# Reordering the gated-unit mixing pipeline and splitting the y hi/lo preparation by token half ahead of the output projection

A Trainium2 kernel in raw Bass, reviewed for correctness before it was run.

## The reference

~~~python
import jax, jax.numpy as jnp
from jax import lax
import numpy as np
D_MODEL = 1024
BATCH = 1
SEQ = 1024
DEPTH = 2
N_A_LAYERS = DEPTH // 2
N_B_LAYERS = DEPTH - N_A_LAYERS
CHUNK = 128
SGU_WIDTH = D_MODEL
SGU_GROUPS = 8
SGU_GROUP_DIM = SGU_WIDTH // SGU_GROUPS
HEAD_DIM = 64
N_Q_HEADS = D_MODEL // HEAD_DIM
N_KV_HEADS = 4
Q_PER_KV = N_Q_HEADS // N_KV_HEADS
WINDOW = 128
BLOCK = WINDOW
D_FF = ((8 * D_MODEL // 3 + 255) // 256) * 256
CONV_WIDTH = 3
EPS = 1e-6
kernel_name = "yoco_gmlp_swa_sink_convffn"
def rms_norm(x, g):
    xf = x.astype(jnp.float32)
    y = xf * lax.rsqrt(jnp.mean(xf * xf, axis=-1, keepdims=True) + EPS)
    return (y * g.astype(jnp.float32)).astype(x.dtype)
def alibi_slopes(n_heads):
    h = jnp.arange(1, n_heads + 1, dtype=jnp.float32)
    return jnp.exp2(-8.0 * h / n_heads)
def causal_depthwise_conv(h, w, b):
    c = h.shape[-1]
    y = lax.conv_general_dilated(
        h, w[:, None, :].astype(h.dtype), window_strides=(1,),
        padding=[(CONV_WIDTH - 1, 0)], dimension_numbers=("NWC", "WIO", "NWC"),
        feature_group_count=c)
    return y + b.astype(h.dtype)
def conv_ffn(x, g_norm, w_in, conv_w, conv_b, w_out):
    h = rms_norm(x, g_norm)
    hu = causal_depthwise_conv(h @ w_in, conv_w, conv_b)
    gate, up = jnp.split(hu, 2, axis=-1)
    return (jax.nn.silu(gate) * up) @ w_out
def chunked_sgu(x, g_norm, w_in, g_v, w_s, b_s, w_out):
    b, s, _ = x.shape
    nc = s // CHUNK
    h = rms_norm(x, g_norm)
    z = jax.nn.gelu(h @ w_in, approximate=False)
    u, v = jnp.split(z, 2, axis=-1)
    v = rms_norm(v, g_v).reshape(b, nc, CHUNK, SGU_GROUPS, SGU_GROUP_DIM)
    tril = jnp.tril(jnp.ones((CHUNK, CHUNK), dtype=bool))
    w_causal = jnp.where(tril[None], w_s, 0).astype(v.dtype)
    sv = jnp.einsum("gts,bnsgc->bntgc", w_causal, v) + b_s.T.astype(v.dtype)[None, None, :, :, None]
    y = u.reshape(b, nc, CHUNK, SGU_GROUPS, SGU_GROUP_DIM) * sv
    return y.reshape(b, s, SGU_WIDTH) @ w_out
def to_band(t):
    b, s, hk, hd = t.shape
    blk = t.reshape(b, s // BLOCK, BLOCK, hk, hd)
    prev = jnp.pad(blk[:, :-1], ((0, 0), (1, 0), (0, 0), (0, 0), (0, 0)))
    return jnp.concatenate([prev, blk], axis=2)
def shared_kv(x, g_kv, w_kv, g_k):
    b, s, _ = x.shape
    kv = rms_norm(x, g_kv) @ w_kv
    k, v = jnp.split(kv, 2, axis=-1)
    k = rms_norm(k.reshape(b, s, N_KV_HEADS, HEAD_DIM), g_k)
    v = v.reshape(b, s, N_KV_HEADS, HEAD_DIM)
    return to_band(k), to_band(v)
def swa_sink_attention(x, k_band, v_band, g_norm, w_q, g_q, sinks, w_o):
    b, s, _ = x.shape
    nb = s // BLOCK
    q = (rms_norm(x, g_norm) @ w_q).reshape(b, s, N_Q_HEADS, HEAD_DIM)
    q = rms_norm(q, g_q).reshape(b, nb, BLOCK, N_KV_HEADS, Q_PER_KV, HEAD_DIM)
    logits = jnp.einsum("bntkgd,bnskd->bnkgts", q, k_band).astype(jnp.float32)
    logits = logits * (HEAD_DIM ** -0.5)
    t_idx = jnp.arange(BLOCK)[:, None]
    j_idx = jnp.arange(2 * BLOCK)[None, :]
    dist = t_idx + BLOCK - j_idx
    in_window = (dist >= 0) & (dist < WINDOW)
    first_blk = (jnp.arange(nb) == 0)[:, None, None] & (j_idx < BLOCK)[None]
    mask = in_window[None] & ~first_blk
    slopes = alibi_slopes(N_Q_HEADS).reshape(N_KV_HEADS, Q_PER_KV)
    bias = -slopes[:, :, None, None] * dist.astype(jnp.float32)[None, None]
    logits = jnp.where(mask[None, :, None, None], logits + bias[None, None], -jnp.inf)
    sink = sinks.astype(jnp.float32).reshape(N_KV_HEADS, Q_PER_KV)[None, None, :, :, None, None]
    m = jnp.maximum(jnp.max(logits, axis=-1, keepdims=True), sink)
    p = jnp.exp(logits - m)
    denom = jnp.sum(p, axis=-1, keepdims=True) + jnp.exp(sink - m)
    p = (p / denom).astype(v_band.dtype)
    o = jnp.einsum("bnkgts,bnskd->bntkgd", p, v_band).reshape(b, s, N_Q_HEADS * HEAD_DIM)
    return o @ w_o
def setup_inputs(seed: int = 0) -> dict:
    key = jax.random.key(seed)
    ks = jax.random.split(key, 20)
    def nrm(k, shape, scale):
        return jax.random.normal(k, shape, jnp.float32) * scale
    def gain(k, shape):
        return 1.0 + 0.1 * jax.random.normal(k, shape, jnp.float32)
    qd = N_Q_HEADS * HEAD_DIM
    return {
        "x": nrm(ks[0], (BATCH, SEQ, D_MODEL), 1.0),
        "a_norm": gain(ks[1], (N_A_LAYERS, D_MODEL)),
        "a_w_in": nrm(ks[2], (N_A_LAYERS, D_MODEL, 2 * SGU_WIDTH), D_MODEL ** -0.5),
        "a_v_norm": gain(ks[3], (N_A_LAYERS, SGU_WIDTH)),
        "a_w_s": nrm(ks[4], (N_A_LAYERS, SGU_GROUPS, CHUNK, CHUNK), CHUNK ** -0.5),
        "a_b_s": gain(ks[5], (N_A_LAYERS, SGU_GROUPS, CHUNK)),
        "a_w_out": nrm(ks[6], (N_A_LAYERS, SGU_WIDTH, D_MODEL), SGU_WIDTH ** -0.5),
        "f_norm": gain(ks[7], (DEPTH, D_MODEL)),
        "f_w_in": nrm(ks[8], (DEPTH, D_MODEL, 2 * D_FF), D_MODEL ** -0.5),
        "f_conv_w": nrm(ks[9], (DEPTH, CONV_WIDTH, 2 * D_FF), CONV_WIDTH ** -0.5),
        "f_conv_b": nrm(ks[10], (DEPTH, 2 * D_FF), 0.02),
        "f_w_out": nrm(ks[11], (DEPTH, D_FF, D_MODEL), D_FF ** -0.5),
        "kv_norm": gain(ks[12], (D_MODEL,)),
        "w_kv": nrm(ks[13], (D_MODEL, 2 * N_KV_HEADS * HEAD_DIM), D_MODEL ** -0.5),
        "k_norm": gain(ks[14], (HEAD_DIM,)),
        "b_norm": gain(ks[15], (N_B_LAYERS, D_MODEL)),
        "b_w_q": nrm(ks[16], (N_B_LAYERS, D_MODEL, qd), D_MODEL ** -0.5),
        "b_q_norm": gain(ks[17], (N_B_LAYERS, HEAD_DIM)),
        "b_sinks": nrm(ks[18], (N_B_LAYERS, N_Q_HEADS), 1.0),
        "b_w_o": nrm(ks[19], (N_B_LAYERS, qd, D_MODEL), qd ** -0.5),
    }
def reference(x, a_norm, a_w_in, a_v_norm, a_w_s, a_b_s, a_w_out,
              f_norm, f_w_in, f_conv_w, f_conv_b, f_w_out,
              kv_norm, w_kv, k_norm,
              b_norm, b_w_q, b_q_norm, b_sinks, b_w_o):
    k_band = None
    v_band = None
    for layer in range(DEPTH):
        if layer < N_A_LAYERS:
            i = layer
            x = x + chunked_sgu(x, a_norm[i], a_w_in[i], a_v_norm[i], a_w_s[i], a_b_s[i], a_w_out[i])
        else:
            j = layer - N_A_LAYERS
            x = x + swa_sink_attention(x, k_band, v_band, b_norm[j], b_w_q[j], b_q_norm[j],
                                       b_sinks[j], b_w_o[j])
        x = x + conv_ffn(x, f_norm[layer], f_w_in[layer], f_conv_w[layer], f_conv_b[layer],
                         f_w_out[layer])
        if layer == N_A_LAYERS - 1:
            k_band, v_band = shared_kv(x, kv_norm, w_kv, k_norm)
    return x
_drawn_inputs = setup_inputs
def setup_inputs(seed=0):
    import zlib
    import numpy as np
    out = dict(_drawn_inputs(seed))
    spreads = {}
    factors = {'f_conv_b': 3.245, 'k_norm': 3.597, 'b_norm': 3.514, 'b_q_norm': 3.514, 'b_sinks': 8.0}
    for name, (base, spread) in spreads.items():
        noise = np.random.default_rng([zlib.crc32(name.encode()), seed]).standard_normal(out[name].shape)
        drawn = base * np.exp(spread * noise) if base else spread * noise
        out[name] = __import__('jax').numpy.asarray(drawn.astype(out[name].dtype))
    for name, factor in factors.items():
        out[name] = (out[name] * factor).astype(out[name].dtype)
    return out
~~~

## The kernel before

This version passed the check below.

Parts that the change does not touch are left out, as marked.

~~~python
from contextlib import ExitStack
import concourse.bass as bass
from concourse import mybir
P = 128
D = 1024
T = 1024
KT = D // P
NCH = T // P
HALF = T // 2
HD = 64
NKV = 4
QPK = 4
FF = 2816
FT = FF // P
PAIRS = FT // 2
HB = 1024
RING = 2
EPS = 1e-6
MASKED = 1e30
ALU = mybir.AluOpType
ACT = mybir.ActivationFunctionType
F32 = mybir.dt.float32
F32R = mybir.dt.float32r
AX_X = mybir.AxisListType.X
COL_A_NORM = 0
COL_F_NORM = COL_A_NORM + KT
COL_KV_NORM = COL_F_NORM + 2 * KT
COL_B_NORM = COL_KV_NORM + KT
COL_A_V = COL_B_NORM + KT
COL_QG = COL_A_V + KT
COL_KG = COL_QG + 1
COL_SINK = COL_KG + 1
COL_CONV = COL_SINK + 16
N_PARAM = COL_CONV + 2 * 4 * 2 * FT
R_BANK = ((6, 7), (2, 5), (6, 7), (2, 5))
SPREAD_AT = {0: 0, 1: 2, 3: 4}
LOADS_BEFORE_KV = 4 * KT // 2
ADDED = (0, 14, 30, 44)
OUTS_A = 2 * KT
COLS_A = D // 512
COLS_ALL = (D + 2 * NKV * HD + D) // 512
TILES_A = KT // 2
BANKS_A = OUTS_A // 2
BANKS_B = BANKS_A + NKV * KT
ARENA = 212800
SUB = 4 * P
RING_F = 7
LEAD = 5
QUADS = 2 * PAIRS
STEPS = 7 * PAIRS
PLAIN_W = 8
PLAIN_P = 16
FW_IN = PLAIN_W + 7 * (QUADS - 2)
FW = FW_IN + STEPS
PROD_IN = PLAIN_P + 7 * (QUADS - 2)
PROD_F = PROD_IN + STEPS
COPIES = 8 + 2 * (QUADS - 2)
ADDS = 5 * (QUADS - 2)
LOADS_F = QUADS // 2
B11, B21, T1, T4, B22, T2, T3, B12 = range(8)
SUMS = ("S1", "S2", "S3", "S4")
RAW = {"A11": 0, "A12": 1, "A22": 3}
PRODUCTS = {"P1": ("A11", B11, 0, True), "P6": ("S2", T2, 1, True), "P2": ("A12", B21, 0, False),
            "P7": ("S3", T3, 1, False), "P5": ("S1", T1, 2, True), "P4": ("A22", T4, 1, False),
            "P3": ("S4", B22, 2, False)}
ORDER = ("P1", "P6", "P2", "P7", "P5", "P4", "P3")
STEADY = [(q, p) for q in range(2) for p in ORDER]
PLAIN_BANK = (((0, 1), (6, 7)), ((3, 4), (2, 1)))
PLAIN_AT = {(0, 0, 0): 1, (0, 1, 0): 2, (1, 0, 0): 3, (1, 1, 0): 4, (0, 0, 1): 5, (0, 1, 1): 6, (1, 0, 1): 7, (1, 1, 1): 8}
TOKENS_BESIDE = ((), (), (0,), (1,), (2,), (3,), (4, 5), (6, 7))
TAIL = 6 * PAIRS
BANKS_U, BANKS_V = (0, 1, 6, 7), (2, 3, 4, 5)
A12, A11, A21, A22 = range(4)
OUT_STEPS = ("P2", "P1", "P5", "P6", "P4", "P7", "P3")
OUT_DIRECT = {0: (0, A12), 1: (PAIRS, A11), 4: (2 * PAIRS, A22)}
OUT_SUMMED = {2: 32, 3: 48, 6: 64}
OUT_TARGETS = (((0, 0, 1),), ((0, 0, 1),), ((1, 0, -1), (1, 4, 1)), ((1, 0, 1),), ((0, 4, 1),),
               ((0, 4, -1), (1, 4, -1)), ((1, 0, 1),))
OUT_ADDS = [(s, d, half, first + d, sign) for s in range(7) for d in range(4) for half, first, sign in OUT_TARGETS[s]]
TOKEN_GROUPS = ((0, 4), (4, 8), (8, PAIRS))
PRIOR = (9, 10, 13, 11, 12, 15, 16)
# ... lines 82 to 118 left out
def build(nc, x_t, w_av, w_au, w_ao, w_f_in, w_f_out, w_kv, w_q, w_o, w_s, b_s, params, c_dram, x_dram, out_t):
    ctx = ExitStack()
    with ctx:
        def sem(name):
            return ctx.enter_context(nc.semaphore(name))
        start = (nc.sbuf_base + 31) // 32 * 32
        plan = [0]
        ctx.enter_context(nc.sbuf_tensor("arena", [P, ARENA // 4], F32))
# ... lines 127 to 216 left out
        banks = ctx.enter_context(nc.psum_tensor("banks", [P, 8, HALF], F32))
# ... lines 218 to 270 left out
        out_free = [sem(f"out_free{s}") for s in range(2)]
        vr_root = sem("vr_root")
        vr_rec = sem("vr_rec")
        vf_done = sem("vf_done")
        vn_hi_done = sem("vn_hi_done")
        vn_ready = sem("vn_ready")
        mix_full = sem("mix_full")
        mix_gain = sem("mix_gain")
        mix_free = sem("mix_free")
        ug_done = sem("ug_done")
        y_done = sem("y_done")
        y_hi_done = sem("y_hi_done")
        y_ready = sem("y_ready")
        ws_hi_done = sem("ws_hi_done")
        ws_ready = sem("ws_ready")
        bs_landed = sem("bs_landed")
        kv_copied = sem("kv_copied")
        hsq_done = sem("hsq_done")
        hms_done = sem("hms_done")
# ... lines 290 to 346 left out
        def _(sp):
            use = [Count() for _ in range(RING)]
            def load(slot, src):
                n = use[slot]
                if n.some():
                    sp.wait_ge(w_ready[slot], n.now())
                sp.dma_start(w_raw[:, slot, :], src).then_inc(w_landed[slot], 16)
                n.add()
            sp.dma_start(par[:, :], params).then_inc(par_landed, 16)
            def x_load(half, *ks):
                tok = slice(half * HALF, (half + 1) * HALF)
                for k in ks:
                    sp.dma_start(xT[:, half, k, :], x_t[k * P:(k + 1) * P, tok]).then_inc(x_landed[half][k // 2], 16)
            x_load(0, 0, 1)
            load(0, w_av[0])
# ... lines 362 to 366 left out
            sp.dma_start(bs_bc[:, :, :].rearrange("p g t -> p (g t)"),
                         b_s.rearrange("(a n) -> a n", a=1).broadcast_to([P, HB])).then_inc(bs_landed, 16)
            def looped(first, trips, body, strides):
                with sp.Fori(first, first + trips) as i:
                    for c, st in zip(use, strides):
# ... lines 372 to 383 left out
            def x_save(layer, half):
                for b in range(2):
                    sp.wait_ge(out_free[b], (BANKS_B if layer else BANKS_A) - (0 if half else KT // 2))
                sp.dma_start(x_dram[half].rearrange("p k t -> p (k t)"),
                             xT[:, half, :, :].rearrange("p k t -> p (k t)")).then_inc(x_saved[half], 16)
            def quad(q, src, splits=None):
                if splits is not None:
                    sp.wait_ge(fw_ready, splits)
# ... lines 392 to 657 left out
        def _(act):
            use = [Count() for _ in range(RING)]
            def split(slot, landed=w_landed, by=16):
                act.wait_ge(landed[slot], use[slot].add() * by)
                nc.scalar.activation(w_hi[:, slot, :], w_raw[:, slot, :], ACT.Copy).then_inc(w_hi_done[slot], 1)
            def split_scaled(slot, src=w_raw):
                act.wait_ge(w_scaled[slot], use[slot].add() - LOADS_BEFORE_KV)
                nc.scalar.activation(w_hi[:, slot, :], src[:, slot, :], ACT.Copy).then_inc(w_hi_done[slot], 1)
            def square(norm, half, k):
                j = 7 * half + k - 1
# ... lines 668 to 671 left out
            def root(norm, half):
                c = slice(4 * half, 4 * half + 4)
                act.wait_ge(rec_done, 2 * norm + half + 1)
                nc.scalar.activation(small[:, 2, c], small[:, 3, c], ACT.Sqrt).then_inc(root_done, 1)
            def loop(first, trips, counts, body):
                with act.Fori(first, first + trips) as i:
                    for c, st in counts:
# ... lines 679 to 702 left out
            nc.scalar.activation(wst[:, :, 0, :], ug[:, 0, :].rearrange("p (g t) -> p g t", g=8),
                                 ACT.Copy).then_inc(ws_hi_done, 1)
            cols = [Count(), Count()]
            halves = Count()
# ... lines 707 to 711 left out
            def rows_keep(half):
                act.wait_ge(r_full, half + 1)
                nc.scalar.activation(acc[:, half, :], banks[:, R_BANK[0][half], :], ACT.Copy).then_inc(rows_kept, 1)
            def v_gelu(s, cb):
                for n in range(NCH):
# ... lines 717 to 736 left out
            g_n = Count()
            def vn_upper(n):
                act.wait_ge(vf_done, n)
                nc.scalar.activation(vn_hi[:, :, :], nrm[:, 0, :].rearrange("p (n c) -> p n c", c=P),
                                     ACT.Copy).then_inc(vn_hi_done, 1)
            def gate(s):
                act.wait_ge(tile_full[s], tiles[s].add())
                split(s)
                act.wait_ge(u_scaled[s], tiles[s].now())
                nc.scalar.activation(ug[:, s, :], ug[:, s, :], ACT.Gelu).then_inc(tile_free[s], 1)
            def mixed(g):
                act.wait_ge(mix_full, g_n.add())
                nc.scalar.activation(nrm[:, 1, :].rearrange("p (n t) -> p n t", t=P),
                                     flat(4, 4).rearrange("p (n t) -> p n t", t=2 * P)[:, :, P:2 * P],
                                     ACT.Copy, scale=par[:, bass.ds(g + COL_A_V, 1)]).then_inc(mix_gain, 1)
            vn_upper(1)
            gate(0)
            def u_step(g, s):
                mixed(g)
                vn_upper(g_n.now(1))
                gate(1 - s)
            def u_body(i):
                u_step(i * 2, 0)
                u_step(i * 2 + 1, 1)
            loop(0, 3, [(use[0], 1), (use[1], 1), (tiles[0], 1), (tiles[1], 1), (g_n, 2)], u_body)
            mixed(6)
            vn_upper(8)
            def y_upper(g):
                act.wait_ge(y_done, g + 1)
                nc.scalar.activation(h_hi_a[:, bass.ds(g, 1), :].rearrange("p a (n t) -> p (a n) t", t=P),
                                     v_sb[:, :, bass.ds(g * P, P)], ACT.Copy).then_inc(y_hi_done, 1)
            act.wait_ge(tile_full[1], tiles[1].add())
            y_upper(0)
            y_upper(1)
            split(1)
            mixed(7)
            act.wait_ge(u_scaled[1], tiles[1].now())
            nc.scalar.activation(ug[:, 1, :], ug[:, 1, :], ACT.Gelu).then_inc(tile_free[1], 1)
            with act.Fori(2, KT) as g:
                y_upper(g)
            def block_upper(layer, b):
                act.wait_ge(raw_landed[b // 4], 16 * (LOADS_F * layer + 1))
                if b == 4:
                    act.wait_ge(out_full[1], BANKS_B if layer else BANKS_A)
                nc.scalar.activation(plain_hi[b], raw[b // 4][:, (0, 2, 1, 3)[b % 4], :],
                                     ACT.Copy).then_inc(fw_hi_done, 1)
            def token_upper(layer, t, k):
                f0, u0 = 16 * layer, 16 * layer
                if t in (B11, B21, B12, B22):
                    act.wait_ge(t_scaled, f0 + operand_at(t, k))
                else:
                    act.wait_ge(t_sums, u0 + sum_at(t, k))
                nc.scalar.activation(t_hi[t][:, k, :], t_f32(t, k), ACT.Copy).then_inc(t_hi_done, 1)
            def o_square(i, s, half):
                act.wait_ge(out_free[s], i + (4 * half + 1))
                act.wait_ge(sq_added, i * 2 + (ADDED[1] + 8 * half + s - 1))
                nc.scalar.activation(sqs[:, s, :], xT[:, half, bass.ds(i * 2 + s, 1), :]
                                     .rearrange("p a t -> p (a t)"), ACT.Square).then_inc(sq_done, 1)
            def o_body(i):
                for s in range(2):
                    o_square(i, s, 0)
                    split(s)
            nc.scalar.preload_act_table(ACT.Sqrt)
            loop(0, 4, [(use[0], 1), (use[1], 1)], o_body)
            for dt in range(KT):
                o_square(dt // 2, dt % 2, 1)
                if dt < KT - 2:
                    split(dt % 2)
                if dt == 0:
                    for b in range(4):
                        block_upper(0, b)
                    root(1, 0)
                for k in TOKENS_BESIDE[dt]:
                    token_upper(0, (B11, B21)[k // 4], k % 4)
            def kv_upper(half, k):
# ... lines 812 to 817 left out
                nc.scalar.activation(h_hi_b[:, k, half * HALF:(half + 1) * HALF], xT[:, half, k, :],
                                     ACT.Copy).then_inc(h_hi_done, 1)
            def ffn(layer, norm):
                w0, p0, e0, m0 = FW * layer - 6, PROD_F * layer + 2, ADDS * layer - 10, COPIES * layer + 4
                d0, s0, k0 = FT * layer, 4 * (QUADS - 2) * layer - 8, 2 * QUADS * layer
                p2 = PROD_F * layer + PROD_IN
                conv = COL_CONV + layer * 8 * FT
                def upper(i, n, second=False):
                    q, p = STEADY[n % 14]
                    source = PRODUCTS[p][0]
# ... lines 828 to 833 left out
                    else:
                        act.wait_ge(sums_done, i * 8 + (s0 + 8 * (n // 14) + 4 * q + SUMS.index(source) + 1))
                    nc.scalar.activation(fw_hi[n % RING_F], weight(q, source), ACT.Copy).then_inc(fw_hi_done, 1)
                def plain_copy(q, r, half):
                    act.wait_ge(prod_full, PROD_F * layer + 8 * half + (2 + 2 * q if half else 4 * q) + r + 3)
                    nc.scalar.activation(z_part(q, r, half), banks[:, PLAIN_BANK[q][half][r], :],
                                         ACT.Copy).then_inc(z_copied, 1)
                def copy(i, q, r, product):
                    act.wait_ge(prod_full, product)
                    act.wait_ge(taps_done, i * 4 + (k0 + 2 * q - 2 - r))
                    nc.scalar.activation(z_part(q, r, 0), banks[:, 3 * q, :], ACT.Copy).then_inc(z_copied, 1)
                def tap(i, q, r, plain=False):
                    if plain:
                        act.wait_ge(z_copied, COPIES * layer + PLAIN_AT[q, r, 1])
# ... lines 848 to 856 left out
                    nc.scalar.activation(y_row(q, r), z_row(q, r), ACT.Identity,
                                         bias=par[:, bass.ds(tile + (conv + 6 * FT), 1)],
                                         scale=par[:, bass.ds(tile + (conv + 4 * FT), 1)]).then_inc(tap_first, 1)
                def silu(i, r):
                    act.wait_ge(taps_done, i * 4 + (k0 + 2 - r))
                    nc.scalar.activation(y_row(0, r), y_row(0, r), ACT.Silu).then_inc(silu_done, 1)
                def body(i, more=True, second=False):
                    for q in range(2):
                        n = 7 * q
# ... lines 866 to 900 left out
                def out_upper(n):
# ... lines 902 to 913 left out
                    else:
                        act.wait_ge(a_summed[min(k // 4, 2)], 64 * layer + OUT_SUMMED[s])
                    nc.scalar.activation(out_slot(n)[0], out_weight(n), ACT.Copy).then_inc(fw_hi_done, 1)
                def gated_upper(n):
                    s, k = n // PAIRS, n % PAIRS
# ... lines 919 to 1132 left out
        def _(dve):
            use = [Count() for _ in range(RING)]
            steps = Count()
            def link(ins):
                ins.then_inc(dve_step, 1)
                dve.wait_ge(dve_step, steps.add())
            def split(slot, src=w_raw):
                dve.wait_ge(w_hi_done[slot], use[slot].add())
                nc.vector.tensor_tensor(w_lo[:, slot, :], src[:, slot, :], w_hi[:, slot, :].bitcast(F32),
                                        ALU.subtract).then_inc(w_ready[slot], 1)
            def refine(r, root, mean, tmp):
                link(nc.vector.tensor_tensor(tmp, root, root, ALU.mult))
# ... lines 1145 to 1161 left out
            def diagonal(half, r):
                nc.vector.tensor_tensor(acc[:, half, :].rearrange("p (b t) -> p b t", t=P),
                                        ident[:, :].unsqueeze(1).broadcast_to([P, 4, P]),
                                        r.unsqueeze(2).broadcast_to([P, 4, P]), ALU.mult).then_inc(diag_done, 1)
            def diagonals(norm, half):
                c = slice(4 * half, 4 * half + 4)
# ... lines 1168 to 1170 left out
            def token_root(norm, half, row):
                c = slice(4 * half, 4 * half + 4)
                dve.wait_ge(root_done, 2 * norm + half + 1)
                refine(small[:, row, c], small[:, 2, c], small[:, 1, c], small[:, 3, c])
            def loop(first, trips, counts, body):
                with dve.Fori(first, first + trips) as i:
                    for c, st in counts:
# ... lines 1178 to 1182 left out
            def add_out(b, dt, half):
                dve.wait_ge(out_full[b], outs[b].add())
                x = xT[:, half, bass.ds(dt, 1), :].rearrange("p a t -> p (a t)")
                nc.vector.tensor_tensor(x, banks[:, 4 + b, :], x, ALU.add).then_inc(out_free[b], 1)
# ... lines 1187 to 1190 left out
            def x_lower(half, k):
                tok = slice(half * HALF, (half + 1) * HALF)
                dve.wait_ge(h_hi_done, 8 * half + k + 1)
                nc.vector.scalar_tensor_tensor(out=h_lo_a[:, k, tok], in0=xT[:, half, k, :],
                                               scalar=par[:, COL_A_NORM + k:COL_A_NORM + k + 1],
                                               in1=h_hi_a[:, k, tok].bitcast(F32),
                                               op0=ALU.mult, op1=ALU.subtract).then_inc(h_ready[k % 2], 1)
            for k in (0, 1):
                x_lower(0, k)
# ... lines 1200 to 1219 left out
            nc.vector.tensor_tensor(wst[:, :, 1, :], ug[:, 0, :].rearrange("p (g t) -> p g t", g=8),
                                    wst[:, :, 0, :].bitcast(F32), ALU.subtract).then_inc(ws_ready, 1)
            cols = [Count(1), Count(1)]
            v_sq = nrm[:, 0:2, :].rearrange("p a (n c) -> p (a n) c", c=256)
# ... lines 1224 to 1231 left out
                link(nc.vector.tensor_reduce(small[:, 0, cb * NCH:(cb + 1) * NCH], v_sq, AX_X, ALU.add))
            link(nc.vector.tensor_reduce(small[:, 1, 0:NCH], small[:, 0, :].rearrange("p (c n) -> p n c", n=NCH),
                                         AX_X, ALU.add))
            link(nc.vector.tensor_scalar(small[:, 1, 0:NCH], small[:, 1, 0:NCH], 1.0 / D, EPS, ALU.mult, ALU.add))
            nc.vector.reciprocal(small[:, 3, 0:NCH], small[:, 1, 0:NCH]).then_inc(vr_rec, 1)
            dve.wait_ge(vr_root, 1)
            refine(small[:, 2, 0:NCH], small[:, 2, 0:NCH], small[:, 1, 0:NCH], small[:, 3, 0:NCH])
            g_n = Count()
            dve.wait_ge(bs_landed, 16)
            def normalised(g, n):
                vf = nrm[:, 0, :].rearrange("p (n c) -> p n c", c=P)
                nc.vector.tensor_tensor(vf, v_sb[:, :, bass.ds(g * P, P)],
                                        small[:, 2, 0:NCH].unsqueeze(2).broadcast_to([P, NCH, P]),
                                        ALU.mult).then_inc(vf_done, 1)
                dve.wait_ge(vn_hi_done, n)
                nc.vector.tensor_tensor(vn_lo[:, :, :], vf, vn_hi[:, :, :].bitcast(F32),
                                        ALU.subtract).then_inc(vn_ready, 1)
            def mixed(g, s, between=nothing):
                dve.wait_ge(mix_gain, g_n.add())
                m = nrm[:, 1, :].rearrange("p (n t) -> p n t", t=P)
                nc.vector.scalar_tensor_tensor(
                    out=m, in0=flat(4, 4).rearrange("p (n t) -> p n t", t=2 * P)[:, :, 0:P],
                    scalar=par[:, bass.ds(g + COL_A_V, 1)], in1=m,
                    op0=ALU.mult, op1=ALU.add).then_inc(mix_free, 1)
                dve.wait_ge(mix_free, g_n.now())
                between()
                link(nc.vector.tensor_tensor(m, m, bs_bc[:, bass.ds(g, 1), :].broadcast_to([P, NCH, P]), ALU.add))
                dve.wait_ge(tile_free[s], tiles[s].now())
                nc.vector.tensor_tensor(v_sb[:, :, bass.ds(g * P, P)], m,
                                        ug[:, s, :].rearrange("p (n t) -> p n t", t=P), ALU.mult).then_inc(y_done, 1)
            tiles = [Count(1), Count(0)]
            def scaled_u(s):
                dve.wait_ge(tile_full[s], tiles[s].now())
                nc.vector.tensor_tensor(ug[:, s, :], flat(2 * s, 2), acc[:, :, :].rearrange("p b t -> p (b t)"),
                                        ALU.mult).then_inc(u_scaled[s], 1)
            dve.wait_ge(rows_kept, 2)
            normalised(0, 1)
            scaled_u(0)
            split(0)
            def u_step(g, s):
                mixed(g, s)
                normalised(g + 1, g_n.now(1))
                tiles[1 - s].add()
                scaled_u(1 - s)
                split(1 - s)
            def u_body(i):
                u_step(i * 2, 0)
                u_step(i * 2 + 1, 1)
            loop(0, 3, [(use[0], 1), (use[1], 1), (g_n, 2), (steps, 2), (tiles[0], 1), (tiles[1], 1)], u_body)
            mixed(6, 0)
            normalised(7, 8)
            tiles[1].add()
            scaled_u(1)
            def y_lower(g):
                dve.wait_ge(y_hi_done, g + 1)
                nc.vector.tensor_tensor(h_lo_a[:, bass.ds(g, 1), :].rearrange("p a (n t) -> p (a n) t", t=P),
                                        v_sb[:, :, bass.ds(g * P, P)],
                                        h_hi_a[:, bass.ds(g, 1), :].rearrange("p a (n t) -> p (a n) t", t=P)
                                        .bitcast(F32), ALU.subtract).then_inc(y_ready, 1)
            y_lower(0)
            y_lower(1)
            split(1)
            mixed(7, 1, lambda: y_lower(2))
            with dve.Fori(3, KT) as g:
                y_lower(g)
            link(nc.vector.memset(acc[:, :, :], 0.0))
            def block_lower(layer, b):
                dve.wait_ge(fw_hi_done, FW * layer + b + 1)
                nc.vector.tensor_tensor(plain_lo[b], raw[b // 4][:, (0, 2, 1, 3)[b % 4], :], plain_hi[b].bitcast(F32),
                                        ALU.subtract).then_inc(fw_ready, 1)
            def scaled(layer, norm, half, k):
                gain = COL_F_NORM + KT * layer
                if k == 0:
                    dve.wait_ge(r_full, SPREAD_AT[norm] + half + 1)
# ... lines 1306 to 1309 left out
            def token_lower(layer, t, k):
                dve.wait_ge(t_hi_done, 32 * layer + operand_at(t, k))
                if t in (T1, T2):
                    dve.wait_ge(t_sums, 16 * layer + sum_at(T2 if t == T1 else T4, k))
                nc.vector.tensor_tensor(t_lo[t][:, k, :], t_f32(t, k), t_hi[t][:, k, :].bitcast(F32),
                                        ALU.subtract).then_inc(t_ready, 1)
            def o_add(i, s, half):
                add_out(s, i * 2 + s, half)
                dve.wait_ge(sq_done, i * 2 + (16 + 8 * half + s + 1))
                dve.wait_ge(sq_added, i * 2 + (ADDED[1] + 8 * half + s - 1))
                nc.vector.tensor_tensor(acc[:, half, :], acc[:, half, :], sqs[:, s, :],
                                        ALU.add).then_inc(sq_added, 1)
            def o_body(i):
                for s in range(2):
                    o_add(i, s, 0)
                    split(s)
            loop(0, 4, [(use[0], 1), (use[1], 1)] + [(c, 1) for c in outs], o_body)
            for dt in range(KT):
                o_add(dt // 2, dt % 2, 1)
                if dt < KT - 2:
                    split(dt % 2)
                if dt == 0:
                    mean_square(1, 0)
                    for b in range(4):
                        block_lower(0, b)
                    diagonals(1, 0)
# ... lines 1336 to 1340 left out
            def ffn(layer, norm, beside, ending):
# ... lines 1342 to 1345 left out
                def lower(i, n):
                    q, p = STEADY[n % 14]
                    dve.wait_ge(fw_hi_done, i * 14 + (w0 + n + 1))
                    nc.vector.tensor_tensor(fw_lo[n % RING_F], weight(q, PRODUCTS[p][0]),
                                            fw_hi[n % RING_F].bitcast(F32), ALU.subtract).then_inc(fw_ready, 1)
                def u2(i, q, end):
                    dve.wait_ge(prod_full, end)
                    dve.wait_ge(z_copied, i * 4 + (m0 + 2 * q + 1))
                    nc.vector.tensor_tensor(z_part(q, 0, 1), banks[:, 3 * q + 1, :], z_part(q, 1, 0),
                                            ALU.subtract).then_inc(z_added, 1)
                def u3(i, q, end):
                    dve.wait_ge(prod_full, end)
                    nc.vector.tensor_tensor(z_part(q, 1, 1), banks[:, 3 * q + 1, :], z_part(q, 1, 0),
                                            ALU.subtract).then_inc(z_added, 1)
                def c22(i, q, end):
                    dve.wait_ge(prod_full, end)
                    dve.wait_ge(z_added, i * 10 + (e0 + 5 * q + 2))
                    nc.vector.tensor_tensor(z_part(q, 1, 1), z_part(q, 1, 1), banks[:, 3 * q + 2, :],
                                            ALU.subtract).then_inc(z_added, 1)
                def c21(i, q, end):
                    dve.wait_ge(prod_full, end)
                    nc.vector.tensor_tensor(z_part(q, 1, 0), banks[:, 3 * q + 1, :], z_part(q, 1, 0),
                                            ALU.subtract).then_inc(z_added, 1)
                def c12(i, q, end):
                    dve.wait_ge(prod_full, end)
                    nc.vector.tensor_tensor(z_part(q, 0, 1), banks[:, 3 * q + 2, :], z_part(q, 0, 1),
                                            ALU.subtract).then_inc(z_added, 1)
                def tap_1(i, q, r):
                    dve.wait_ge(tap_first, i * 4 + (k0 + 2 * q + 2 - r))
# ... lines 1375 to 1385 left out
                def product(i, r):
                    dve.wait_ge(silu_done, i * 2 + (d0 + 2 - r))
                    dve.wait_ge(taps_done, i * 4 + (k0 + 4 - r))
                    nc.vector.tensor_tensor(y_row(1, r), y_row(1, r), y_row(0, r), ALU.mult).then_inc(c_done, 1)
                def body(i, more=True, second=False):
                    for q in range(2):
                        n = 7 * q
# ... lines 1393 to 1431 left out
                def out_lower(n):
# ... lines 1433 to 1435 left out
                    dve.wait_ge(fw_hi_done, w2 + n + 1)
                    nc.vector.tensor_tensor(lo, out_weight(n), hi.bitcast(F32), ALU.subtract).then_inc(fw_ready, 1)
                def gated_lower(n):
                    dve.wait_ge(c_hi_done, c0 + n + 1)
                    nc.vector.tensor_tensor(tok_lo[n % 3], out_token(n), tok_hi[n % 3].bitcast(F32),
                                            ALU.subtract).then_inc(c_ready, 1)
                def token_sum(n):
                    s, k = n // PAIRS, n % PAIRS
# ... lines 1444 to 1697 left out
        def _(pe):
            use = [Count() for _ in range(RING)]
            def loop(first, trips, counts, body):
                with pe.Fori(first, first + trips) as i:
                    for c, st in counts:
# ... lines 1703 to 1712 left out
            def spread(norm, half):
                pe.wait_ge(diag_done, SPREAD_AT[norm] + half + 1)
                nc.tensor.matmul(banks[:, R_BANK[norm][half], :], ones[:, :], acc[:, half, :], start=True,
                                 stop=True).then_inc(r_full, 1)
            def h_wait(norm, half, k):
                pe.wait_ge(h_ready[k % 2], 8 * norm_at(norm) + 4 * half + k // 2 + 1)
            def three(out, w_h, w_l, m_h, m_l, start, stop, **kw):
                nc.tensor.matmul(out, w_h, m_h, start=start, stop=False, **kw)
                nc.tensor.matmul(out, w_h, m_l, start=False, stop=False, **kw)
                return nc.tensor.matmul(out, w_l, m_h, start=False, stop=stop, **kw)
            cols = [Count(1), Count(1)]
            def columns(s, h_hi, h_lo, norm=None, beside={}):
                pe.wait_ge(cols_free[s], cols[s].now())
                def piece(n, k):
# ... lines 1727 to 1731 left out
                for half in range(2):
                    for kh in range(2):
                        if half == 0:
                            pe.wait_ge(w_ready[kh], use[kh].add())
                        if norm is not None:
                            for k in range(4 * kh, 4 * kh + 4):
# ... lines 1738 to 1747 left out
                                    beside[kh, n]()
                        if half:
                            mm.then_inc(cols_full[s] if kh else cols_half, 1)
                cols[s].add()
            tiles = [Count(), Count()]
            def rows(slot, s, h_hi, h_lo):
                pe.wait_ge(w_ready[slot], use[slot].add())
                if tiles[s].some():
                    pe.wait_ge(tile_free[s], tiles[s].now())
                for half in range(2):
                    tok = slice(half * HALF, (half + 1) * HALF)
                    for k in range(KT):
                        mm = three(banks[:, 2 * s + half, :], w_hi[:, slot, k * P:(k + 1) * P],
                                   w_lo[:, slot, k * P:(k + 1) * P], h_hi[:, k, tok], h_lo[:, k, tok],
                                   k == 0, k == KT - 1)
                mm.then_inc(tile_full[s], 1)
                tiles[s].add()
            outs = [Count() for _ in range(2)]
            def out_bank(b, pieces):
                if outs[b].some():
                    pe.wait_ge(out_free[b], outs[b].now())
                for n, (w_h, w_l, m_h, m_l) in enumerate(pieces):
                    mm = three(banks[:, 4 + b, :], w_h, w_l, m_h, m_l, n == 0, n == len(pieces) - 1)
                mm.then_inc(out_full[b], 1)
                outs[b].add()
            def pair_out(b, slot, d, half, c_hi, c_lo):
                tok = slice(half * HALF, (half + 1) * HALF)
                out_bank(b, [(w_hi[:, slot, k * 512 + d * P:k * 512 + (d + 1) * P],
                              w_lo[:, slot, k * 512 + d * P:k * 512 + (d + 1) * P],
                              c_hi[:, k, tok], c_lo[:, k, tok]) for k in range(2)])
            def pair_outs(slot, c_hi, c_lo):
                pe.wait_ge(w_ready[slot], use[slot].add())
                for d in range(4):
                    for half in range(2):
# ... lines 1782 to 1787 left out
            columns(1, h_hi_a, h_lo_a, None, {(0, 0): lambda: mean(0, 1, 14), (1, 0): spreads_0,
                                              (1, 3): lambda: pe.wait_ge(rows_kept, 2)})
            for s in (0, 1):
                columns(s, h_hi_a, h_lo_a)
            pe.wait_ge(cols_free[0], cols[0].now())
            g_n = Count()
            def mix(g):
                pe.wait_ge(vn_ready, g_n.now(1))
                if g_n.some():
                    pe.wait_ge(mix_free, g_n.now())
                w = wst[:, bass.ds(g, 1), :, :].rearrange("p g a t -> p (g a t)")
                for n in range(NCH):
                    to = banks[:, 4 + n // 2, n % 2 * 256:(n % 2 + 1) * 256]
                    nc.tensor.matmul(to, vn_hi[:, n, :], w, start=True, stop=False)
                    mm = nc.tensor.matmul(to, vn_lo[:, n, :], w, start=False, stop=True)
                mm.then_inc(mix_full, 1)
                g_n.add()
            rows(0, 0, h_hi_a, h_lo_a)
            mix(0)
            rows(1, 1, h_hi_a, h_lo_a)
            def u_body(i):
                mix(i * 2 + 1)
                rows(0, 0, h_hi_a, h_lo_a)
                mix(i * 2 + 2)
                rows(1, 1, h_hi_a, h_lo_a)
            loop(0, 3, [(use[0], 1), (use[1], 1), (tiles[0], 1), (tiles[1], 1), (g_n, 2)], u_body)
            mix(7)
            pe.wait_ge(mix_free, KT)
            def o_step(s, half, k):
                tok = slice(half * HALF, (half + 1) * HALF)
                mm = three(banks[:, 4 + s, :], w_hi[:, s, k * P:(k + 1) * P], w_lo[:, s, k * P:(k + 1) * P],
                           h_hi_a[:, k, tok], h_lo_a[:, k, tok], k == 0, k == KT - 1)
                if k == KT - 1:
                    mm.then_inc(out_full[s], 1)
            def o_tile(s, half):
                pe.wait_ge(w_ready[s], use[s].add())
                pe.wait_ge(out_free[s], outs[s].now())
                for k in range(KT):
                    o_step(s, half, k)
                outs[s].add()
            pe.wait_ge(w_ready[0], use[0].add())
            use[1].add()
            for s in range(2):
                outs[s].add()
            for k in (0, 1):
                pe.wait_ge(y_ready, k + 1)
                o_step(0, 0, k)
            pe.wait_ge(w_ready[1], use[1].now())
            for k in (0, 1):
                o_step(1, 0, k)
            for k in range(2, KT):
                pe.wait_ge(y_ready, k + 1)
                for s in range(2):
                    o_step(s, 0, k)
            def o_body(half):
                o_tile(0, half)
                o_tile(1, half)
            o_counts = [(use[0], 1), (use[1], 1)] + [(c, 1) for c in outs]
            loop(1, 3, o_counts, lambda i: o_body(0))
            o_tile(0, 1)
            mean(1, 0, ADDED[1] + 8)
            o_tile(1, 1)
            spread(1, 0)
            loop(5, 3, o_counts, lambda i: o_body(1))
            def ffn(layer, norm):
                w0, p0, e0, m0 = FW * layer - 6, PROD_F * layer + 2, ADDS * layer - 10, COPIES * layer + 4
                r0, f0 = 32 * layer, 16 * layer
                w2, p2 = FW * layer + FW_IN, PROD_F * layer + PROD_IN
                def plain(q, half, kh):
# ... lines 1857 to 2071 left out
def kernel(**inputs):
# ... lines 2073 to 2090 left out
    params = np.concatenate(
        [per_tile(a["a_norm"]), per_tile(a["f_norm"]), per_tile(a["kv_norm"]), per_tile(a["b_norm"]),
         per_tile(a["a_v_norm"]), np.tile(a["b_q_norm"].reshape(HD, 1), (2, 1)),
         np.tile(a["k_norm"].reshape(HD, 1), (2, 1)), np.tile(a["b_sinks"].reshape(1, -1), (P, 1)), *conv], 1)
# ... lines 2095 to 2111 left out
    for name, array in arrays.items():
        feeds[f"in_{name}"] = np.ascontiguousarray(array)
        args.append(nc.dram_tensor(f"in_{name}", array.shape, F32, kind="ExternalInput").ap())
    args.append(nc.dram_tensor("c_scratch", (2 * FT, P, T), F32).ap())
    args.append(nc.dram_tensor("x_scratch", (2, P, KT, HALF), F32).ap())
    args.append(nc.dram_tensor("out_t", (D, T), F32, kind="ExternalOutput").ap())
# ... lines 2118 to 2121 left out
~~~

## The change

The change shortens the serial part of the chunked spatial gating unit. The normalisation of v runs one group further ahead. The last u tile on PE is split into two token halves with `mix(7)` placed between them. A new semaphore `u_half` releases the first token half of `h_hi_a`/`h_lo_a` early, so y can be split into high and low parts there while PE still computes the second half. The second-half y splits then run beside the first output-projection tiles, whose loops on ACT and DVE are unrolled to hold them.

~~~diff
--- before.py
+++ after.py
@@ -276,9 +276,9 @@
         vn_ready = sem("vn_ready")
         mix_full = sem("mix_full")
         mix_gain = sem("mix_gain")
         mix_free = sem("mix_free")
-        ug_done = sem("ug_done")
+        u_half = sem("u_half")
         y_done = sem("y_done")
         y_hi_done = sem("y_hi_done")
         y_ready = sem("y_ready")
         ws_hi_done = sem("ws_hi_done")
@@ -751,30 +751,35 @@
                                      ACT.Copy, scale=par[:, bass.ds(g + COL_A_V, 1)]).then_inc(mix_gain, 1)
             vn_upper(1)
             gate(0)
             def u_step(g, s):
+                act.wait_ge(mix_full, g_n.now(1))
+                vn_upper(g_n.now(2))
                 mixed(g)
-                vn_upper(g_n.now(1))
                 gate(1 - s)
             def u_body(i):
                 u_step(i * 2, 0)
                 u_step(i * 2 + 1, 1)
             loop(0, 3, [(use[0], 1), (use[1], 1), (tiles[0], 1), (tiles[1], 1), (g_n, 2)], u_body)
+            act.wait_ge(mix_full, 7)
+            vn_upper(8)
             mixed(6)
-            vn_upper(8)
-            def y_upper(g):
+            def y_upper(half, g):
+                tok, n = slice(half * HALF, (half + 1) * HALF), slice(4 * half, 4 * half + 4)
                 act.wait_ge(y_done, g + 1)
-                nc.scalar.activation(h_hi_a[:, bass.ds(g, 1), :].rearrange("p a (n t) -> p (a n) t", t=P),
-                                     v_sb[:, :, bass.ds(g * P, P)], ACT.Copy).then_inc(y_hi_done, 1)
+                nc.scalar.activation(h_hi_a[:, g, tok].rearrange("p (n t) -> p n t", t=P),
+                                     v_sb[:, n, g * P:(g + 1) * P], ACT.Copy).then_inc(y_hi_done, 1)
+            act.wait_ge(u_half, 1)
+            for g in range(5):
+                y_upper(0, g)
+            mixed(7)
+            for g in (5, 6):
+                y_upper(0, g)
             act.wait_ge(tile_full[1], tiles[1].add())
-            y_upper(0)
-            y_upper(1)
             split(1)
-            mixed(7)
             act.wait_ge(u_scaled[1], tiles[1].now())
             nc.scalar.activation(ug[:, 1, :], ug[:, 1, :], ACT.Gelu).then_inc(tile_free[1], 1)
-            with act.Fori(2, KT) as g:
-                y_upper(g)
+            y_upper(0, 7)
             def block_upper(layer, b):
                 act.wait_ge(raw_landed[b // 4], 16 * (LOADS_F * layer + 1))
                 if b == 4:
                     act.wait_ge(out_full[1], BANKS_B if layer else BANKS_A)
@@ -791,14 +796,15 @@
                 act.wait_ge(out_free[s], i + (4 * half + 1))
                 act.wait_ge(sq_added, i * 2 + (ADDED[1] + 8 * half + s - 1))
                 nc.scalar.activation(sqs[:, s, :], xT[:, half, bass.ds(i * 2 + s, 1), :]
                                      .rearrange("p a t -> p (a t)"), ACT.Square).then_inc(sq_done, 1)
-            def o_body(i):
-                for s in range(2):
-                    o_square(i, s, 0)
-                    split(s)
             nc.scalar.preload_act_table(ACT.Sqrt)
-            loop(0, 4, [(use[0], 1), (use[1], 1)], o_body)
+            for dt in range(KT):
+                o_square(dt // 2, dt % 2, 0)
+                split(dt % 2)
+                if dt < 4:
+                    for g in (2 * dt, 2 * dt + 1):
+                        y_upper(1, g)
             for dt in range(KT):
                 o_square(dt // 2, dt % 2, 1)
                 if dt < KT - 2:
                     split(dt % 2)
@@ -1237,13 +1243,14 @@
             dve.wait_ge(vr_root, 1)
             refine(small[:, 2, 0:NCH], small[:, 2, 0:NCH], small[:, 1, 0:NCH], small[:, 3, 0:NCH])
             g_n = Count()
             dve.wait_ge(bs_landed, 16)
-            def normalised(g, n):
-                vf = nrm[:, 0, :].rearrange("p (n c) -> p n c", c=P)
+            vf = nrm[:, 0, :].rearrange("p (n c) -> p n c", c=P)
+            def normalised(g):
                 nc.vector.tensor_tensor(vf, v_sb[:, :, bass.ds(g * P, P)],
                                         small[:, 2, 0:NCH].unsqueeze(2).broadcast_to([P, NCH, P]),
                                         ALU.mult).then_inc(vf_done, 1)
+            def vn_lower(n):
                 dve.wait_ge(vn_hi_done, n)
                 nc.vector.tensor_tensor(vn_lo[:, :, :], vf, vn_hi[:, :, :].bitcast(F32),
                                         ALU.subtract).then_inc(vn_ready, 1)
             def mixed(g, s, between=nothing):
@@ -1253,10 +1260,10 @@
                     out=m, in0=flat(4, 4).rearrange("p (n t) -> p n t", t=2 * P)[:, :, 0:P],
                     scalar=par[:, bass.ds(g + COL_A_V, 1)], in1=m,
                     op0=ALU.mult, op1=ALU.add).then_inc(mix_free, 1)
                 dve.wait_ge(mix_free, g_n.now())
+                link(nc.vector.tensor_tensor(m, m, bs_bc[:, bass.ds(g, 1), :].broadcast_to([P, NCH, P]), ALU.add))
                 between()
-                link(nc.vector.tensor_tensor(m, m, bs_bc[:, bass.ds(g, 1), :].broadcast_to([P, NCH, P]), ALU.add))
                 dve.wait_ge(tile_free[s], tiles[s].now())
                 nc.vector.tensor_tensor(v_sb[:, :, bass.ds(g * P, P)], m,
                                         ug[:, s, :].rearrange("p (n t) -> p n t", t=P), ALU.mult).then_inc(y_done, 1)
             tiles = [Count(1), Count(0)]
@@ -1264,37 +1271,44 @@
                 dve.wait_ge(tile_full[s], tiles[s].now())
                 nc.vector.tensor_tensor(ug[:, s, :], flat(2 * s, 2), acc[:, :, :].rearrange("p b t -> p (b t)"),
                                         ALU.mult).then_inc(u_scaled[s], 1)
             dve.wait_ge(rows_kept, 2)
-            normalised(0, 1)
+            normalised(0)
+            vn_lower(1)
             scaled_u(0)
             split(0)
+            dve.wait_ge(vn_ready, 1)
+            normalised(1)
             def u_step(g, s):
+                vn_lower(g_n.now(2))
                 mixed(g, s)
-                normalised(g + 1, g_n.now(1))
+                normalised(g + 2)
                 tiles[1 - s].add()
                 scaled_u(1 - s)
                 split(1 - s)
             def u_body(i):
                 u_step(i * 2, 0)
                 u_step(i * 2 + 1, 1)
             loop(0, 3, [(use[0], 1), (use[1], 1), (g_n, 2), (steps, 2), (tiles[0], 1), (tiles[1], 1)], u_body)
+            vn_lower(8)
             mixed(6, 0)
-            normalised(7, 8)
-            tiles[1].add()
-            scaled_u(1)
-            def y_lower(g):
-                dve.wait_ge(y_hi_done, g + 1)
-                nc.vector.tensor_tensor(h_lo_a[:, bass.ds(g, 1), :].rearrange("p a (n t) -> p (a n) t", t=P),
-                                        v_sb[:, :, bass.ds(g * P, P)],
-                                        h_hi_a[:, bass.ds(g, 1), :].rearrange("p a (n t) -> p (a n) t", t=P)
-                                        .bitcast(F32), ALU.subtract).then_inc(y_ready, 1)
-            y_lower(0)
-            y_lower(1)
-            split(1)
-            mixed(7, 1, lambda: y_lower(2))
-            with dve.Fori(3, KT) as g:
-                y_lower(g)
+            def y_lower(half, g):
+                tok, n = slice(half * HALF, (half + 1) * HALF), slice(4 * half, 4 * half + 4)
+                dve.wait_ge(y_hi_done, KT * half + g + 1)
+                nc.vector.tensor_tensor(h_lo_a[:, g, tok].rearrange("p (n t) -> p n t", t=P),
+                                        v_sb[:, n, g * P:(g + 1) * P],
+                                        h_hi_a[:, g, tok].rearrange("p (n t) -> p n t", t=P).bitcast(F32),
+                                        ALU.subtract).then_inc(y_ready, 1)
+            def last_tile():
+                for g in (5, 6):
+                    y_lower(0, g)
+                tiles[1].add()
+                scaled_u(1)
+                split(1)
+            for g in range(5):
+                y_lower(0, g)
+            mixed(7, 1, last_tile)
+            y_lower(0, 7)
             link(nc.vector.memset(acc[:, :, :], 0.0))
             def block_lower(layer, b):
                 dve.wait_ge(fw_hi_done, FW * layer + b + 1)
                 nc.vector.tensor_tensor(plain_lo[b], raw[b // 4][:, (0, 2, 1, 3)[b % 4], :], plain_hi[b].bitcast(F32),
@@ -1318,13 +1332,14 @@
                 dve.wait_ge(sq_done, i * 2 + (16 + 8 * half + s + 1))
                 dve.wait_ge(sq_added, i * 2 + (ADDED[1] + 8 * half + s - 1))
                 nc.vector.tensor_tensor(acc[:, half, :], acc[:, half, :], sqs[:, s, :],
                                         ALU.add).then_inc(sq_added, 1)
-            def o_body(i):
-                for s in range(2):
-                    o_add(i, s, 0)
-                    split(s)
-            loop(0, 4, [(use[0], 1), (use[1], 1)] + [(c, 1) for c in outs], o_body)
+            for dt in range(KT):
+                o_add(dt // 2, dt % 2, 0)
+                split(dt % 2)
+                if dt < 4:
+                    for g in (2 * dt, 2 * dt + 1):
+                        y_lower(1, g)
             for dt in range(KT):
                 o_add(dt // 2, dt % 2, 1)
                 if dt < KT - 2:
                     split(dt % 2)
@@ -1753,16 +1768,28 @@
             def rows(slot, s, h_hi, h_lo):
                 pe.wait_ge(w_ready[slot], use[slot].add())
                 if tiles[s].some():
                     pe.wait_ge(tile_free[s], tiles[s].now())
-                for half in range(2):
-                    tok = slice(half * HALF, (half + 1) * HALF)
-                    for k in range(KT):
-                        mm = three(banks[:, 2 * s + half, :], w_hi[:, slot, k * P:(k + 1) * P],
-                                   w_lo[:, slot, k * P:(k + 1) * P], h_hi[:, k, tok], h_lo[:, k, tok],
-                                   k == 0, k == KT - 1)
-                mm.then_inc(tile_full[s], 1)
-                tiles[s].add()
+                rows_half(slot, s, 0, h_hi, h_lo)
+                rows_half(slot, s, 1, h_hi, h_lo)
+            def rows_half(slot, s, half, h_hi, h_lo, signal=None):
+                tok = slice(half * HALF, (half + 1) * HALF)
+                for k in range(KT):
+                    mm = three(banks[:, 2 * s + half, :], w_hi[:, slot, k * P:(k + 1) * P],
+                               w_lo[:, slot, k * P:(k + 1) * P], h_hi[:, k, tok], h_lo[:, k, tok],
+                               k == 0, k == KT - 1)
+                if half:
+                    mm.then_inc(tile_full[s], 1)
+                    tiles[s].add()
+                elif signal is not None:
+                    mm.then_inc(signal, 1)
+            def rows_around(slot, s, between, signal=None):
+                pe.wait_ge(w_ready[slot], use[slot].add())
+                if tiles[s].some():
+                    pe.wait_ge(tile_free[s], tiles[s].now())
+                rows_half(slot, s, 0, h_hi_a, h_lo_a, signal)
+                between()
+                rows_half(slot, s, 1, h_hi_a, h_lo_a)
             outs = [Count() for _ in range(2)]
             def out_bank(b, pieces):
                 if outs[b].some():
                     pe.wait_ge(out_free[b], outs[b].now())
@@ -1802,50 +1829,54 @@
                     mm = nc.tensor.matmul(to, vn_lo[:, n, :], w, start=False, stop=True)
                 mm.then_inc(mix_full, 1)
                 g_n.add()
             rows(0, 0, h_hi_a, h_lo_a)
-            mix(0)
-            rows(1, 1, h_hi_a, h_lo_a)
+            rows_around(1, 1, lambda: mix(0))
             def u_body(i):
                 mix(i * 2 + 1)
                 rows(0, 0, h_hi_a, h_lo_a)
                 mix(i * 2 + 2)
                 rows(1, 1, h_hi_a, h_lo_a)
-            loop(0, 3, [(use[0], 1), (use[1], 1), (tiles[0], 1), (tiles[1], 1), (g_n, 2)], u_body)
-            mix(7)
+            loop(0, 2, [(use[0], 1), (use[1], 1), (tiles[0], 1), (tiles[1], 1), (g_n, 2)], u_body)
+            mix(5)
+            rows(0, 0, h_hi_a, h_lo_a)
+            mix(6)
+            rows_around(1, 1, lambda: mix(7), u_half)
             pe.wait_ge(mix_free, KT)
             def o_step(s, half, k):
                 tok = slice(half * HALF, (half + 1) * HALF)
                 mm = three(banks[:, 4 + s, :], w_hi[:, s, k * P:(k + 1) * P], w_lo[:, s, k * P:(k + 1) * P],
                            h_hi_a[:, k, tok], h_lo_a[:, k, tok], k == 0, k == KT - 1)
                 if k == KT - 1:
                     mm.then_inc(out_full[s], 1)
-            def o_tile(s, half):
+            def o_tile(s, half, first=False):
                 pe.wait_ge(w_ready[s], use[s].add())
                 pe.wait_ge(out_free[s], outs[s].now())
                 for k in range(KT):
+                    if first:
+                        pe.wait_ge(y_ready, KT + k + 1)
                     o_step(s, half, k)
                 outs[s].add()
             pe.wait_ge(w_ready[0], use[0].add())
             use[1].add()
             for s in range(2):
                 outs[s].add()
-            for k in (0, 1):
+            for k in range(KT - 1):
                 pe.wait_ge(y_ready, k + 1)
                 o_step(0, 0, k)
             pe.wait_ge(w_ready[1], use[1].now())
-            for k in (0, 1):
+            for k in range(4):
                 o_step(1, 0, k)
-            for k in range(2, KT):
-                pe.wait_ge(y_ready, k + 1)
-                for s in range(2):
-                    o_step(s, 0, k)
+            pe.wait_ge(y_ready, KT)
+            o_step(0, 0, KT - 1)
+            for k in range(4, KT):
+                o_step(1, 0, k)
             def o_body(half):
                 o_tile(0, half)
                 o_tile(1, half)
             o_counts = [(use[0], 1), (use[1], 1)] + [(c, 1) for c in outs]
             loop(1, 3, o_counts, lambda i: o_body(0))
-            o_tile(0, 1)
+            o_tile(0, 1, True)
             mean(1, 0, ADDED[1] + 8)
             o_tile(1, 1)
             spread(1, 0)
             loop(5, 3, o_counts, lambda i: o_body(1))
~~~

## The check

The check is the build for the chip, then a run in the instruction-level simulator with its race detector on. The run must end, and the outputs must be finite and agree with the reference within bounds. The ways it can end:

A. it passes
B. a data race: two accesses to the same memory (SBUF, PSUM or DRAM) that nothing orders, a PSUM bank conflict among them
C. a semaphore race: a wait that different increments can meet, or an increment or clear that is not ordered with a wait and can change what the wait sees
D. deadlock or hang: instructions wait on each other for ever, whether the build finds the cycle, the simulator stops, or the run times out
E. NaN or inf turns up in an output or on the way
F. wrong values: finite, but they differ from the reference by more than the check allows
G. a read of memory that was never written or still holds another tile's data, or an access out of bounds
H. the build refuses the kernel: no space, an operand or instruction that the hardware rules do not allow, or a check of the builder such as low-precision accumulation
I. the chip stops the program with an error

## The review, before the run

**vf, `vn_hi`, `vn_lo`.** DVE now runs `vn_lower(g+2)`, `mixed(g)`, `normalised(g+2)`.
- `normalised(g+2)` overwrites vf after `vn_lower` waited on `vn_hi_done >= g+2`, so ACT has finished reading it.
- ACT overwrites `vn_hi` only after `act.wait_ge(mix_full, g_n.now(1))`, so `mix(g)` has finished. `vn_lo` inherits that order through `vn_hi_done`.
- Indices close: `normalised(7)` runs in step 5 and `vn_lower(8)` follows the loop. Safe.

**Tiles and counts.**
- The PE loop of two trips covers mixes 1–4 and tiles 2–5. The tail adds `mix(5)`, tile 6, `mix(6)`, and tile 7 around `mix(7)`.
- Tile 7 waits for `tile_free[1] >= 3`, and DVE's last wait there is 4. Both are met.
- `steps` still gains two per loop body.

**`h_hi_a`/`h_lo_a`.**
- Half 0 is overwritten after `u_half`, when PE reads only tokens 512–1023.
- Half 1 is overwritten after ACT waited for `tile_full[1] >= 4`. Safe.

**`y_hi_done` and `y_ready`.** Both reach 8 for half 0 and 16 for half 1, in g order. `o_tile(0, 1, True)` waits for `KT + k + 1`. Safe.

**Deadlock.**
- `mix(7)` needs `vn_ready` 8 and `mix_free` 7, both produced before DVE needs tile 7.
- `last_tile` needs `y_hi_done` 7, `tile_full[1]` and ACT's `split(1)`, which ACT issues in that order. No cycle.

**PSUM.**
- Banks 4 and 5 pass from mix to projection through `pe.wait_ge(mix_free, KT)`.
- Half 0 of tile 1 now precedes `mix(0)`. It appears to be covered by the `cols_free[0]` wait, although the bank map of `columns` is not shown.

**m = `nrm[:, 1, :]`.** This place deserves the least trust. ACT `mixed(g)` writes m. DVE then updates it with the `scalar_tensor_tensor` (`mix_free`), adds `bs_bc`, and reads it in the final multiply (`y_done`). ACT's next write must follow that multiply.

In the old code ACT ran `vn_upper(g+2)` after `mixed(g)`. That waited on `vf_done` from `normalised(g+1)`, which DVE issued after the multiply for g. This wait protected m as a side effect.

The new code still has that protection inside the loop. `mixed(g)` follows `vn_upper(g+2)`, so `vf_done >= g+2` comes from `normalised(g+1)`, issued after multiply g−1. For `mixed(6)`, `vf_done >= 8` proves multiply 5.

For `mixed(7)` no `vn_upper` remains. Between `mixed(6)` and `mixed(7)` ACT waits on these only:
- `u_half`, incremented by PE before `mix(7)`.
- `y_done` up to 5, from `for g in range(5): y_upper(0, g)`.
- `mix_full >= 8`.

`mix(7)` itself waits for `vn_ready >= 8`, which DVE produces before `mixed(6)`, and for `mix_free >= 7`. The latter is incremented by the `scalar_tensor_tensor` of group 6, before the `bs_bc` add and the multiply of group 6. The weight and `tile_free[1]` waits of tile 7 date from step 4.

So ACT's write of m for group 7 is not ordered after DVE's read-modify-write add or its `y_done` 7 read for group 6. The first wait that would prove it is `y_upper(0, 6)`, which comes after `mixed(7)`.

In likely timing, PE spends 24 wide matmuls plus the mix, and ACT five half-size copies, so DVE probably finishes first. Values would then come out right, but a detector that follows semaphore order should report the pair. If it credits a wait with every increment already seen, it could miss the pair.

**Other doubt.** `v_sb` now stays live into the first half of the projection. A later DMA into aliased arena space that relies on an earlier event could conflict. Those SP lines are not shown. ACT and DVE writes in the half-1 phase are ordered after the last `y_lower`.

**Numerics and shapes.** The hi/lo arithmetic is the same and only sliced by half. The APs are legal three-dimensional views. No new unwritten reads were found.

Chances: A 0.27, B 0.63, C 0.02, D 0.03, E 0.01, F 0.02, G 0.01, H 0.01, I 0.00.

Forecast: B

## The result

The version failed with a data race.

~~~text
RaceCondition: Single-core race (core 0)
WRITE(nrm_54) without proper synchronization with prior op READ(nrm_54) which is DVE instruction #118, but this WRITE is only synchronized with DVE instructions through #116.
Prior Instruction I-4306 : DVE TensorTensor wait:S[tile_free0]>=4 out=[dt.float32@v_sb_66_set+768:[[8192, 128], [1024, 8], [1, 128]]] in=[dt.float32@nrm_54_set+1024:[[3072, 128], [1, 1024]], dt.float32@ug_71_set:[[2048, 128], [1, 1024]]] op=AluOpType.mult  update:S[y_done]++1
Current Instruction I-1363 : ACT Activation wait:S[mix_full]>=8 out=[dt.float32@nrm_54_set+1024:[[3072, 128], [1, 1024]]] in=[dt.float32@banks_set+2176:[[4096, 128], [256, 8], [1, 128]], 0, dt.float32@par_50_set+47:[[418, 128], [1, 1]], 0] func=ActivationFunctionType.Copy  update:S[mix_gain]++1
~~~

## The repair

A later version passed the same check. Against the failing version:

~~~diff
--- before.py
+++ after.py
@@ -740,18 +740,20 @@
                 nc.scalar.activation(vn_hi[:, :, :], nrm[:, 0, :].rearrange("p (n c) -> p n c", c=P),
                                      ACT.Copy).then_inc(vn_hi_done, 1)
             def gate(s):
                 act.wait_ge(tile_full[s], tiles[s].add())
                 split(s)
                 act.wait_ge(u_scaled[s], tiles[s].now())
                 nc.scalar.activation(ug[:, s, :], ug[:, s, :], ACT.Gelu).then_inc(tile_free[s], 1)
             def mixed(g):
                 act.wait_ge(mix_full, g_n.add())
+                if g_n.some():
+                    act.wait_ge(y_done, g_n.now(-1))
                 nc.scalar.activation(nrm[:, 1, :].rearrange("p (n t) -> p n t", t=P),
                                      flat(4, 4).rearrange("p (n t) -> p n t", t=2 * P)[:, :, P:2 * P],
                                      ACT.Copy, scale=par[:, bass.ds(g + COL_A_V, 1)]).then_inc(mix_gain, 1)
             vn_upper(1)
             gate(0)
             def u_step(g, s):
                 act.wait_ge(mix_full, g_n.now(1))
                 vn_upper(g_n.now(2))
                 mixed(g)
~~~

## Why

The fault is a lost ordering on `m`, the slice `nrm[:, 1, :]` that ACT and DVE share for every group. ACT's `mixed(g)` writes it with the gain applied. DVE then rewrites it with the `scalar_tensor_tensor` that increments `mix_free`, adds `bs_bc` in place, and reads it in the multiply that increments `y_done`. ACT may write group g+1 only after that multiply.

The message names this pair.
- The read waits `S[tile_free0]>=4`. DVE's `tiles[0]` starts at 1 and gains one in each of three trips, so this is `mixed(6, 0)`. The output offset 768 is 6 × 128, which agrees.
- The write uses `par` column 47. `COL_A_V` is 40, so the group is 7, and `mix_full>=8` agrees.

Before the change, ACT ran `mixed(6)`, then `vn_upper(8)`, then `mixed(7)`. `vn_upper(8)` waited for `vf_done` 8, which came from `normalised(7, 8)`. DVE issued that after the multiply of group 6, so a wait meant for `vf` also protected `m`.

The change moves both sides of that wait.
- ACT now runs `vn_upper(8)` before `mixed(6)`.
- DVE issues `normalised(7)` in the step for group 5, straight after that group's multiply, so `vf_done` 8 proves only the multiply of group 5.

Inside the loop and for `mixed(6)` the protection survives: the `vf_done` wait ahead of `mixed(g)` proves the multiply of group g−1. `mixed(7)` has no later `vn_upper` ahead of it. What stands between `mixed(6)` and `mixed(7)` on ACT is:
- `act.wait_ge(u_half, 1)`, incremented by PE before `mix(7)`;
- `y_upper(0, g)` for `range(5)`, which asks for `y_done` up to 5, the multiply of group 4;
- `mix_full` 8. `mix(7)` waits for `vn_ready` 8, which DVE gives before `mixed(6, 0)`, and for `mix_free` 7, given by the `scalar_tensor_tensor` of group 6.

The strongest of these reaches only that `scalar_tensor_tensor`. The add and the multiply follow it on DVE. This fits the message, which says the write is synchronised through DVE instruction #116 while the read is #118. That #117 is the `bs_bc` add is inferred from code order. That add touches `m` too and was equally unordered, although the tool reported only the multiply. The wait for `y_done` 7 exists in `y_upper(0, 6)`, after `mixed(7)`.

The repair adds two lines to ACT's `mixed`: `if g_n.some():` and `act.wait_ge(y_done, g_n.now(-1))`. The wait stands after `g_n.add()`, so for group g the value is g, meaning g multiplies are complete. For group 7 it is 7, which is the multiply the tool named, and DVE's order puts the add before it.

This is a cure. The increment sits on the last reader of `m`, and the wait sits directly before the overwriting instruction. It adds no cycle. The multiply of group 6 needs `mix_gain` 7 and `tile_free[0]` 4, and ACT issues both before `mixed(7)`. For groups 1 to 6 the new wait repeats what `vf_done` already proves, and only group 7 needs it. Nothing in the repair is unrelated.

The evidence does not settle what values the failing version would have computed, because the run stopped at the race. The definition of `Count` is left out, so the reading of `some()` and `now(-1)` rests on their use elsewhere and on the passing run.

## On a chip

Harm is possible: no semaphore stops ACT from writing group 7 into `nrm[:, 1, :]` before DVE has added to and read group 6, and group 6 of y would then be finite but wrong. The Trainium skill's page "Trainium Architecture — The Big Picture" says engines run independently and that unsynchronised access to the same memory is a real hazard. The code leaves some margin, since half a tile of matmuls, `mix(7)` and five ACT copies come before that write, but of these only `mix(7)` must follow the `scalar_tensor_tensor` of group 6; no chip run is shown.

## The review in hindsight

The review was right, in both letter and place. The deciding step was to ask what had protected `m` before the change, and to see that the `vf_done` wait in `vn_upper` did so "as a side effect". It then re-counted that wait under the new order, closing it for the loop and for `mixed(6)`, and found nothing left for `mixed(7)`.

It followed the remaining path through PE down to the exact instruction, the `scalar_tensor_tensor` of group 6, which fits the tool's #116 against #118. It also saw that the wait for `y_done` 7 came only after `mixed(7)`.

The 0.27 left on a pass fits the review's thought that a detector might credit increments already seen. The run reported the pair. The other doubts, the longer life of `v_sb` and the early half of tile 1 in PSUM, drew no report in the repaired version.

## What to carry to other kernels

When a software pipeline is moved one step deeper, list for every moved wait which buffers it protected besides the one it names, and recompute what its value proves in the new order. Check the last iteration after the loop separately: here the loop and `mixed(6)` kept their cover, and only `mixed(7)`, with no later prefetch before it, lost it. Guard a reused buffer with the semaphore of its last reader on each engine that uses it; an earlier instruction's semaphore in the same chain, such as `mix_free` here, does not cover the reads that follow it.
